# Tail of the last chunk: output projection reordered by row tile, final norm of the last two row tiles split into halves across ACT and DVE

A Trainium2 kernel in raw Bass, reviewed for correctness before it was run.

## The reference

~~~python
import math
import jax, jax.numpy as jnp
from jax import lax
import numpy as np
D_MODEL = 1024
BATCH = 1
SEQ = 2048
DEPTH = 1
W_A = D_MODEL // 2
CONV_A_WIDTH = 31
DIFF_HEAD_DIM = 64
N_DIFF_HEADS = 4
W_B = N_DIFF_HEADS * 2 * DIFF_HEAD_DIM
W_C = D_MODEL // 2
CONV_C_WIDTH = 3
N_BRANCH = 3
Q_BLOCK = 128
NORM_EPS = 1e-6
SUBLN_EPS = 1e-5
SPLIT_SIZES = (W_A, W_A, W_A,
               W_B, W_B, W_B, W_B,
               W_C, W_C, W_C, W_C,
               N_BRANCH * D_MODEL)
N_IN = sum(SPLIT_SIZES)
SPLIT_IDX = tuple(int(i) for i in np.cumsum(SPLIT_SIZES)[:-1])
kernel_name = "hybrid_conformer_diffattn_shortconv_gated"
def rmsnorm(x, g, eps=NORM_EPS):
    xf = x.astype(jnp.float32)
    y = xf * lax.rsqrt(jnp.mean(xf * xf, axis=-1, keepdims=True) + eps)
    return (y * g.astype(jnp.float32)).astype(x.dtype)
def layernorm(x, g, b, eps=NORM_EPS):
    xf = x.astype(jnp.float32)
    mu = jnp.mean(xf, axis=-1, keepdims=True)
    var = jnp.mean(jnp.square(xf - mu), axis=-1, keepdims=True)
    y = (xf - mu) * lax.rsqrt(var + eps)
    return (y * g.astype(jnp.float32) + b.astype(jnp.float32)).astype(x.dtype)
def causal_depthwise_conv(u, w):
    k, c = w.shape
    return lax.conv_general_dilated(
        u, w[:, None, :].astype(u.dtype), window_strides=(1,), padding=[(k - 1, 0)],
        dimension_numbers=("NWC", "WIO", "NWC"), feature_group_count=c)
def diff_attention(q, k, v, lam):
    b, s, h, _, dh = q.shape
    nb = s // Q_BLOCK
    qf = q.astype(jnp.float32) * (dh ** -0.5)
    kf = k.astype(jnp.float32)
    vf = v.astype(jnp.float32)
    q_blocks = jnp.moveaxis(qf.reshape(b, nb, Q_BLOCK, h, 2, dh), 1, 0)
    starts = jnp.arange(nb, dtype=jnp.int32) * Q_BLOCK
    kpos = jnp.arange(s, dtype=jnp.int32)
    def one_block(args):
        qb, start = args
        scores = jnp.einsum("bqhmd,bkhmd->bhmqk", qb, kf)
        qpos = start + jnp.arange(Q_BLOCK, dtype=jnp.int32)
        causal = kpos[None, :] <= qpos[:, None]
        scores = jnp.where(causal, scores, -jnp.inf)
        p = jax.nn.softmax(scores, axis=-1)
        a = p[:, :, 0] - lam * p[:, :, 1]
        return jnp.einsum("bhqk,bkhe->bqhe", a, vf)
    o = lax.map(one_block, (q_blocks, starts))
    return jnp.moveaxis(o, 0, 1).reshape(b, s, h, 2 * dh)
def setup_inputs(seed: int = 0) -> dict:
    key = jax.random.key(seed)
    ks = jax.random.split(key, 20)
    f32 = jnp.float32
    nrm = lambda k, shape, scale: jax.random.normal(k, shape, f32) * scale
    return {
        "x": jax.random.normal(ks[0], (BATCH, SEQ, D_MODEL), f32),
        "norm_g": 1.0 + nrm(ks[1], (DEPTH, D_MODEL), 0.05),
        "w_in": nrm(ks[2], (DEPTH, D_MODEL, N_IN), D_MODEL ** -0.5),
        "gate_b": nrm(ks[3], (DEPTH, N_BRANCH * D_MODEL), 0.02),
        "conv_a_w": nrm(ks[4], (DEPTH, CONV_A_WIDTH, W_A), CONV_A_WIDTH ** -0.5),
        "conv_a_b": nrm(ks[5], (DEPTH, W_A), 0.02),
        "ln_a_g": 1.0 + nrm(ks[6], (DEPTH, W_A), 0.05),
        "ln_a_b": nrm(ks[7], (DEPTH, W_A), 0.02),
        "w_a_out": nrm(ks[8], (DEPTH, W_A, D_MODEL), W_A ** -0.5),
        "lam_q1": nrm(ks[9], (DEPTH, DIFF_HEAD_DIM), 0.1),
        "lam_k1": nrm(ks[10], (DEPTH, DIFF_HEAD_DIM), 0.1),
        "lam_q2": nrm(ks[11], (DEPTH, DIFF_HEAD_DIM), 0.1),
        "lam_k2": nrm(ks[12], (DEPTH, DIFF_HEAD_DIM), 0.1),
        "subln_g": 1.0 + nrm(ks[13], (DEPTH, 2 * DIFF_HEAD_DIM), 0.05),
        "w_b_out": nrm(ks[14], (DEPTH, W_B, D_MODEL), W_B ** -0.5),
        "conv_c_w": nrm(ks[15], (DEPTH, CONV_C_WIDTH, W_C), CONV_C_WIDTH ** -0.5),
        "w_c_out": nrm(ks[16], (DEPTH, W_C, D_MODEL), W_C ** -0.5),
        "w_o": nrm(ks[17], (DEPTH, D_MODEL, D_MODEL), D_MODEL ** -0.5),
        "final_g": 1.0 + nrm(ks[18], (D_MODEL,), 0.05),
    }
def reference(x, norm_g, w_in, gate_b, conv_a_w, conv_a_b, ln_a_g, ln_a_b, w_a_out,
              lam_q1, lam_k1, lam_q2, lam_k2, subln_g, w_b_out, conv_c_w, w_c_out,
              w_o, final_g):
    b, s, _ = x.shape
    for l in range(DEPTH):
        h = rmsnorm(x, norm_g[l])
        proj = h @ w_in[l].astype(h.dtype)
        (a_val, a_gate, a_z, q, k, v, b_z,
         c_b, c_c, c_x, c_z, gates) = jnp.split(proj, SPLIT_IDX, axis=-1)
        u = a_val * jax.nn.sigmoid(a_gate)
        u = causal_depthwise_conv(u, conv_a_w[l]) + conv_a_b[l].astype(u.dtype)
        u = jax.nn.silu(layernorm(u, ln_a_g[l], ln_a_b[l]))
        y_a = (u * jax.nn.silu(a_z)) @ w_a_out[l].astype(u.dtype)
        lam_init = 0.8 - 0.6 * math.exp(-0.3 * l)
        lam = (jnp.exp(jnp.sum(lam_q1[l].astype(jnp.float32) * lam_k1[l].astype(jnp.float32)))
               - jnp.exp(jnp.sum(lam_q2[l].astype(jnp.float32) * lam_k2[l].astype(jnp.float32)))
               + lam_init)
        qh = q.reshape(b, s, N_DIFF_HEADS, 2, DIFF_HEAD_DIM)
        kh = k.reshape(b, s, N_DIFF_HEADS, 2, DIFF_HEAD_DIM)
        vh = v.reshape(b, s, N_DIFF_HEADS, 2 * DIFF_HEAD_DIM)
        o = diff_attention(qh, kh, vh, lam)
        o = rmsnorm(o, subln_g[l], SUBLN_EPS) * (1.0 - lam_init)
        o = o.reshape(b, s, W_B).astype(x.dtype)
        y_b = (o * jax.nn.silu(b_z)) @ w_b_out[l].astype(o.dtype)
        yc = c_b * causal_depthwise_conv(c_c * c_x, conv_c_w[l])
        y_c = (yc * jax.nn.silu(c_z)) @ w_c_out[l].astype(yc.dtype)
        g = jax.nn.sigmoid(gates + gate_b[l].astype(gates.dtype)).reshape(b, s, N_BRANCH, D_MODEL)
        merged = g[:, :, 0] * y_a + g[:, :, 1] * y_b + g[:, :, 2] * y_c
        x = x + merged @ w_o[l].astype(merged.dtype)
    return rmsnorm(x, final_g)
_drawn_inputs = setup_inputs
def setup_inputs(seed=0):
    import zlib
    import numpy as np
    out = dict(_drawn_inputs(seed))
    spreads = {}
    factors = {'gate_b': 8.0,
     'conv_a_b': 8.0,
     'ln_a_g': 5.205,
     'ln_a_b': 24.757,
     'lam_q1': 30.025,
     'lam_k1': 44.299,
     'lam_k2': 34.584,
     'subln_g': 4.714,
     'lam_q2': 8.0}
    for name, (base, spread) in spreads.items():
        noise = np.random.default_rng([zlib.crc32(name.encode()), seed]).standard_normal(out[name].shape)
        drawn = base * np.exp(spread * noise) if base else spread * noise
        out[name] = __import__('jax').numpy.asarray(drawn.astype(out[name].dtype))
    for name, factor in factors.items():
        out[name] = (out[name] * factor).astype(out[name].dtype)
    return out
~~~

## The kernel before

This version passed the check below.

Parts that the change does not touch are left out, as marked.

~~~python
from contextlib import ExitStack
import concourse.bass as bass
from concourse import mybir
import numpy as np
F32 = mybir.dt.float32
F32R = mybir.dt.float32r
ALU = mybir.AluOpType
ACT = mybir.ActivationFunctionType
AX = mybir.AxisListType
P = 128
D = 1024
SEQ = 2048
CHUNK = 512
NCHUNK = SEQ // CHUNK
NT = CHUNK // P
KT = D // P
H = 4
KB = 4
TAPS_A = 31
TAPS_C = 3
HALO_A = TAPS_A - 1
HALO_C = TAPS_C - 1
HEAD_TILES = 11
Q_, K_, AG, AV, V_, AZ, CC_, BZ, CX, CB, CZ = range(HEAD_TILES)
M_OUT = 8
NORM_EPS = 1e-6
SUBLN_EPS = 1e-5
LAM_INIT = 0.8 - 0.6 * 1.0
MASKED = -(2.0 ** 100)
FLT_MAX = float(np.finfo(np.float32).max)
OMAX = 2.0 ** 64
OSCALE = 2.0 ** -4
QSCALE = 0.125
COL_CW = 0
COL_CB = COL_CW + H * TAPS_A
COL_LG = COL_CB + H
COL_LB = COL_LG + H
COL_CC = COL_LB + H
COL_GB = COL_CC + H * TAPS_C
COL_SG = COL_GB + 3 * M_OUT
COL_NG = COL_SG + 1
COLS = COL_NG + KT
W_SLOTS = 3
W_GA = H * HEAD_TILES
W_MID = W_GA + M_OUT
W_YA = W_MID + 3 * M_OUT
W_FIN = W_YA + M_OUT // 2
WO_T = 8
W_CHUNK = W_FIN + WO_T
PARTS = 6
FIN_SIGNALS = WO_T + 3
SPAN = PARTS * W_CHUNK
END = SPAN * NCHUNK
HEAD_STEPS = PARTS * HEAD_TILES
G_GA = H * HEAD_TILES
G_MID = G_GA + M_OUT
G_YA = G_MID + 4 * M_OUT
G_CHUNK = G_YA + M_OUT
BANK_CHUNK = G_CHUNK // 2
# ... lines 60 to 108 left out
SCORE_AT = 17
SCORE_SPAN = 55
MAX_LAG = (1, 1, 1, 1)
EXP_LAG = (2, 2, 2, 2)
MAX_ODD = (-15, -5, -3, -1)
EXP_ODD = (-14, -4, -1, -1)
WDIFF_LAG = (3, 3, 3, 3)
WEXP_LAG = (4, 4, 4, 4)
SUM_LAG = (5, 5, 5, 5)
SCALE_LAG = (6, 6, 4, 6)
COMB_LAG = (8, 7, 7, 7)
TURN_LAG = (12, 11, 10, 10)
TURN_GAP = (8, 6, 4, 3)
HI_LAG = (0, 0, 0, -1)
LO_LAG = (1, 1, 1, 0)
PV_LAG = (4, 4, 4, 4)
OCOPY_LAG = (5, 5, 5, 5)
CLAMP_LAG = (6, 6, 6, 6)
OSQ_LAG = (7, 7, 7, 7)
OSUM_LAG = (10, 10, 10, 9)
OVAR_LAG = (11, 11, 11, 10)
OPOW_LAG = (11, 11, 11, 11)
OSCALE_LAG = (13, 13, 13, 12)
STORE_LAG = (0, 14, 14, 13)
BACK_LAG = (0, 24, 24, 24)
ZB_LAG = (0, 32, 32, 32)
ZBHI_LAG = (0, 33, 33, 33)
ZBLO_LAG = (0, 34, 34, 34)
DIRECT_SPREAD = (19, 15, 15, 15)
DIRECT_ZB = (19, 16, 16, 16)
DIRECT_HI = (20, 17, 17, 17)
DIRECT_LO = (21, 18, 18, 18)
Q_LO_AT = 3
K_LO_AT = 1
Z_AT = 1
VTURN_AT = 42
VHI_AT = 43
VLO_AT = 44
ZCHI_AT = 69
ZCLO_AT = 70
LN_AT = (408, 408, 408, 414)
LN_CENTER_AT = 2
LN_SQ_AT = 3
LN_ADD_AT = 5
LN_VAR_AT = 10
LN_POW_AT = 10
LN_SPREAD_AT = 13
LN_APPLY_AT = 15
LN_TANH_AT = 18
LN_PROD_AT = 21
ZA_HI_AT = 23
ZA_LO_AT = 24
X_LOAD_AT = (436, 440)
XN_AT = (452, 444, 444, 0)
XS_AT = (468, 460, 460, 0)
XT_LOADS = 4
XT_LOAD_AT = (459, 451, 451, 0)
XT_LOAD_STEP = 6
XRES_STEP = 4
XT_AT = (469, 461, 461, 0)
XT_STEP = 5
XT_HI = 1
XT_LO = 2
GATE_END = PARTS * (W_GA + 1)
MID_STEPS = 3 * PARTS
MID_AT = PARTS * W_MID
YA_AT = PARTS * W_YA
FIN_AT = PARTS * W_FIN
# ... lines 177 to 185 left out
UNITS = [unit_table(c) for c in range(NCHUNK)]
# ... lines 187 to 201 left out
TURNED = [turned_table(c) for c in range(NCHUNK)]
# ... lines 203 to 206 left out
SPARE = 14
# ... lines 208 to 217 left out
STORES = (2 * H - 1) * (NCHUNK - 1)
# ... lines 219 to 238 left out
HEAD_TAPS = (58, 46, 24, 0)
HEADS_FROM = 40
HEADS_TO = 264
AFTER_FROM = 268
DVE_SPLITS = 44
DVE_SPLIT_AT = 3
OPENING_LAG = 2
OPENING = [(r, k - OPENING_LAG * r) for k in range(KT + OPENING_LAG) for r in range(2)
# ... lines 247 to 260 left out
ROOMS = [room_table(c) for c in range(NCHUNK)]
TAPS = [tap_table(c) for c in range(NCHUNK)]
# ... lines 263 to 276 left out
TURN = turn_table()
LAST_O = [TURN["s", c, H - 1, 1] for c in range(NCHUNK)]
def build(nc, x, x_t, w_stream, cols, final_g, lam_v, out, kd, vd, ws, rs):
    with ExitStack() as ctx:
        def sb(name, shape, dt=F32):
            return ctx.enter_context(nc.sbuf_tensor(name, shape, dt))
        def psum(name, shape):
            return ctx.enter_context(nc.psum_tensor(name, shape, F32))
        def sem(name):
            return ctx.enter_context(nc.semaphore(name))
        hT = sb("hT", [P, 2, KT, CHUNK], F32R)
        KM = sb("KM", [P, 2, SEQ], F32R)
        VM = sb("VM", [P, SEQ // P, 2 * P], F32R)
        mTh = KM[:, :, :].rearrange("p m (k n) -> p (m k) n", n=CHUNK)
        mTl = VM[:, :, :].rearrange("p (m k) n -> p m (k n)", m=M_OUT)
        PX = sb("PX", [P, 2, KB, 2, CHUNK])
        xres = PX[:, 1, :, :, :].rearrange("p t m n -> p t (m n)")
        ZA = sb("ZA", [P, 2, KB, CHUNK], F32R)
        QM = ZA[:, 0, 0:2, :]
        AT = ZA[:, 1, :, :].rearrange("p (u a) n -> p u a n", u=2)
        ZB = sb("ZB", [P, 2, KB, CHUNK], F32R)
        ZC = sb("ZC", [P, 2, KB, CHUNK], F32R)
        Wraw = sb("Wraw", [P, 2, D])
        Wp = sb("Wp", [P, W_SLOTS, 2, D], F32R)
        SZA = sb("SZA", [P, H, CHUNK])
        UC = sb("UC", [P, H, CHUNK])
        UA = sb("UA", [P, H * (HALO_A + CHUNK)])
        U4 = UA[:, :].rearrange("p (h n) -> p h n", h=H)
        AS = UA[:, 0:H * CHUNK].rearrange("p (h n) -> p h n", h=H)
        ffull = UA[:, D:2 * D]
        V2 = sb("V2", [P, HALO_C + CHUNK])
        VT = V2[:, 0:CHUNK]
        ACCS = sb("ACCS", [P, 2, CHUNK])
        ACC, ACC2 = ACCS[:, 0, :], ACCS[:, 1, :]
        junk = ACCS[:, :, :].rearrange("p a n -> p (a n)")
        CT = sb("CT", [P, CHUNK])
        lamt = CT[:, 0:256].rearrange("p (a n) -> p a n", n=64)
        Y = sb("Y", [P, CHUNK])
        TG = sb("TG", [P, 2, CHUNK])
        SZB = sb("SZB", [P, CHUNK])
        LT = [SZB[:, :], Y[:, :], ACC2, VT]
# ... lines 318 to 339 left out
        PJ = [psum(f"PJ{b}", [P, CHUNK]) for b in range(2)]
        SC = [psum(f"SC{b}", [P, 2, CHUNK]) for b in range(2)]
        TB = psum("TB", [P, CHUNK])
        OB = psum("OB", [P, CHUNK])
        FIRST_BANKS = [OB, SC[1][:, 1, :]]
        FIN_BANKS = [[SC[0][:, 0, :], SC[0][:, 1, :], SC[1][:, 0, :], SC[1][:, 1, :]],
# ... lines 346 to 368 left out
        osum_done, ovar_ready, opow_done, on_ready, o_spread, zf_ready = (
            sem("osum_done"), sem("ovar_ready"), sem("opow_done"), sem("on_ready"), sem("o_spread"), sem("zf_ready"))
        o_copied, gate_copied, scale_stored = sem("o_copied"), sem("gate_copied"), sem("scale_stored")
        scale_loaded = sem("scale_loaded")
        zb_hi, zb_lo = sem("zb_hi"), sem("zb_lo")
        zcf_ready, zc_hi, zc_lo = sem("zcf_ready"), sem("zc_hi"), sem("zc_lo")
        conv_done, ln_sum, ln_mean, ln_d, ln_sq, ln_sqsum, var_done = (
            sem("conv_done"), sem("ln_sum"), sem("ln_mean"), sem("ln_d"), sem("ln_sq"), sem("ln_sqsum"), sem("var_done"))
        ln_var, ln_pow, ln_diag, ln_bcast, ln_n, ln_tanh = (
            sem("ln_var"), sem("ln_pow"), sem("ln_diag"), sem("ln_bcast"), sem("ln_n"), sem("ln_tanh"))
        zaf_ready, za_hi, za_lo = sem("zaf_ready"), sem("za_hi"), sem("za_lo")
        s_ready, acc_ready, mt_hi, mt_lo = sem("s_ready"), sem("acc_ready"), sem("mt_hi"), sem("mt_lo")
        xsq_done, xvar_ready, xpow_done, x_diag_ready = (
            sem("xsq_done"), sem("xvar_ready"), sem("xpow_done"), sem("x_diag_ready"))
        x_spread_done, h_full, h_hi, h_lo = sem("x_spread_done"), sem("h_full"), sem("h_hi"), sem("h_lo")
        rsq_done, rvar_ready, rpow_done, row_ready = (
            sem("rsq_done"), sem("rvar_ready"), sem("rpow_done"), sem("row_ready"))
        const_pool = sem("const_pool")
        lam_dot, lam_exp = sem("lam_dot"), sem("lam_exp")
        dve_step = sem("dve_step")
        def room(r):
            return PX[:, r // (2 * KB), r // 2 % KB, r % 2, :]
        def probs(c, h, t, j, m):
            return room(ROOMS[c][0][h, t, j, m][0])
        def room_free(eng, done):
            if done is not None:
                eng.wait_ge(comb_done if done[0] == "comb" else t_done, done[1])
        def pair_rooms(c):
            if c > 0:
                return [Wraw[:, 0, k * 2 * P:(k + 1) * 2 * P] for k in range(4)]
            return [room(SPARE + k // 2)[:, k % 2 * 2 * P:(k % 2 + 1) * 2 * P] for k in range(4)]
        OV = Wraw[:, 1, 0:2 * P]
# ... lines 401 to 403 left out
        def merged(m):
            return PX[:, 1, m % 4, m // 4, :]
        def xrow(t):
            return (SZA if t < 2 else UC)[:, 2 * (t % 2):2 * (t % 2) + 2, :].rearrange("p a n -> p (a n)")
        xdiag = SZB
# ... lines 409 to 415 left out
        def weight_used(eng, c, i):
            if i < W_FIN:
                eng.wait_ge(group_done, G_CHUNK * c + last_group(i) + 1)
            elif i < W_CHUNK - 1:
                eng.wait_ge(fin_done, FIN_SIGNALS * c + i - W_FIN + 1)
            else:
                eng.wait_ge(fin_done, FIN_SIGNALS * (c + 1))
        block = ctx.enter_context(nc.Block())
        @block.sync
        def _(sp):
# ... lines 426 to 428 left out
            def store_split(w):
                k = w % W_SLOTS
                sp.wait_ge(w_lo, w + 1)
                sp.dma_start(ws[w, :, :, :], Wp[:, k, :, :].bitcast(F32)).then_inc(w_stored[k], 16)
            def load_split(c, i):
                k, before = weight_slot(c, i), W_CHUNK * c + i - W_SLOTS
# ... lines 435 to 437 left out
                if c == 1:
                    sp.wait_ge(w_stored[i % W_SLOTS], 16 * (i // W_SLOTS + 1))
                sp.dma_start(Wp[:, k, :, :].bitcast(F32), ws[i, :, :, :]).then_inc(w_back[k], 16)
            def load_x(c, t):
                if t < 2:
                    wait(sp, zaf_ready, H * c)
                else:
                    wait(sp, za_lo, H * c)
                sp.dma_start(xrow(t), x[0, c * CHUNK + t * P:c * CHUNK + (t + 1) * P, :]).then_inc(x_loaded[t], 16)
            def load_xt(c, q):
                n = KT // XT_LOADS
# ... lines 449 to 459 left out
            def load_keys(c, h, j):
                if h == 0:
                    sp.wait_ge(fin_done, FIN_SIGNALS * c)
                    sp.wait_ge(k_stored, 16 * H * c)
                else:
# ... lines 465 to 467 left out
            def load_values(c, h, j):
                if h == 0:
                    sp.wait_ge(fin_done, FIN_SIGNALS * c)
                    sp.wait_ge(v_stored, 16 * H * c)
                else:
# ... lines 473 to 480 left out
            def store_values(c, h):
                sp.wait_ge(tb_free, TURN["v", c, h] + 1)
                sp.dma_start(vd[h, :, NT * c:NT * (c + 1), :],
                             VM[:, NT * c:NT * (c + 1), :].bitcast(F32)).then_inc(v_stored, 16)
            def store_rows(c, t):
                sp.wait_ge(row_ready, NT * c + t + 1)
                sp.dma_start(out[0, c * CHUNK + t * P:c * CHUNK + (t + 1) * P, :], xres[:, t, :]
                             ).then_inc(out_stored, 16)
            for t in range(NT):
                load_x(0, t)
# ... lines 491 to 501 left out
            for c in range(NCHUNK):
                for p in range(SPAN):
# ... lines 504 to 535 left out
                    if p == LN_AT[c] + LN_POW_AT + 1:
                        sp.wait_ge(var_done, c + 1)
                        sp.dma_start(ffull, final_g[0:1, :].to_broadcast([P, D])).then_inc(f_loaded, 16)
                    if c < NCHUNK - 1:
                        if p == X_LOAD_AT[0]:
                            load_x(c + 1, 0)
                            load_x(c + 1, 1)
                        if p == X_LOAD_AT[1]:
                            load_x(c + 1, 2)
                            load_x(c + 1, 3)
                        for q in range(XT_LOADS):
                            if p == XT_LOAD_AT[c] + XT_LOAD_STEP * q:
                                load_xt(c + 1, q)
                    for t in range(NT):
                        if p == FIN_AT + 5 + XRES_STEP * t:
                            load_xres(c, t)
            for t in range(NT):
                store_rows(NCHUNK - 1, t)
            sp.wait_ge(out_stored, 16 * NT * NCHUNK)
            sp.wait_ge(k_stored, 16 * H * (NCHUNK - 1))
            sp.wait_ge(scale_stored, 16 * STORES)
            sp.wait_ge(v_stored, 16 * H * (NCHUNK - 1))
        @block.tensor
        def _(pe):
            def weight_ready(c, i):
                if c == 0:
                    pe.wait_ge(w_lo, i + 1)
                else:
                    k, w = weight_slot(c, i), W_CHUNK * c + i
                    pe.wait_ge(w_back[k], 16 * (w // W_SLOTS - (W_CHUNK - 1 - k) // W_SLOTS))
            def project(c, r, i, ktiles, rhs, lo, hi, off=0):
                slot = weight_slot(c, i)
                for n in range(lo, hi):
                    k, q = divmod(n, 3)
# ... lines 570 to 572 left out
                if hi == 3 * ktiles:
                    mm.then_inc(group_done, 1)
            def free_bank(c, r):
                if r == 1:
                    wait(pe, fin_freed, 8 * c)
                if c > 0 or r > 3:
                    wait(pe, pj_free[bank(r)], bank_use(c, r))
            def opening_part(p):
                for n in range(4 * p, 4 * p + 4):
# ... lines 582 to 587 left out
                    project(0, r, r, KT, hT, 3 * k + q, 3 * k + q + 1)
            def row_part(c, r, i, part):
                if part == 0:
                    weight_ready(c, i)
                    free_bank(c, r)
                project(c, r, i, KT, hT, 4 * part, 4 * part + 4)
            def y_part(c, m, g, i, part, off):
                r = y_group(m, g)
                if part == 0:
                    weight_ready(c, i)
                    free_bank(c, r)
                    if m == 0 and g == 1:
                        pe.wait_ge(zb_lo, 2 * H * (c + 1))
                    if m == 0 and g == 2:
                        pe.wait_ge(zc_lo, H * (c + 1))
                    if m == 0 and g == 0:
                        pe.wait_ge(za_lo, H * (c + 1))
                project(c, r, i, KB, (ZA, ZB, ZC)[g], 4 * part, 4 * part + 4, off)
            def fin_part(c, i, part):
                half, w = i // 4, W_FIN + i
                if part == 0:
                    weight_ready(c, w)
                    if half == 0:
                        pe.wait_ge(mt_lo, M_OUT * c + 2 * (i + 1))
                    if i == 0:
                        for k in range(2):
                            pe.wait_ge(sc_free[k], units_before(c + 1) // 2)
                    if i == 4:
                        pe.wait_ge(ln_var, c + 1)
                        pe.wait_ge(pj_free[0], BANK_CHUNK * (c + 1))
                for n in range(4 * part, 4 * part + 4):
                    t, kk, q = n // 6, n // 3 % 2, n % 3
                    k = 2 * (i % 4) + kk
                    if i == 4 and n in (12, 18):
                        pe.wait_ge(fin_freed, 8 * c + t - 1)
                    mm = pe.matmul(FIN_BANKS[half][t], (mTl if q == 1 else mTh)[:, k, t * P:(t + 1) * P],
                                   Wp[:, weight_slot(c, w), 1 if q == 2 else 0, kk * CHUNK:(kk + 1) * CHUNK],
                                   start=(k == 0 and q == 0), stop=(k == KT - 1 and q == 2))
                    if n % PARTS == PARTS - 1 and (i == WO_T - 1 or t == NT - 1):
                        mm.then_inc(fin_done, 1)
            def spread_scales(c):
                if c > 0:
                    pe.wait_ge(tb_free, LAST_O[c - 1] + 1)
                    pe.wait_ge(ln_n, H * c)
                for t in range(NT):
                    pe.wait_ge(x_diag_ready, NT * c + t + 1)
                    mm = pe.matmul(TB[:, t * P:(t + 1) * P], onesf[:, :], xdiag[:, t * P:(t + 1) * P],
                                   start=True, stop=True)
                mm.then_inc(x_spread_done, 1)
            def scores(c, h, t, j):
                pair = [(t, j), divmod(t * (c + 1) + j + 1, c + 1)]
                if t == 0 and j == 0:
                    for r in (head_group(h, K_), head_group(h, Q_)):
                        pe.wait_ge(pj_free[bank(r)], bank_use(c, r) + 1)
                    wait(pe, fin_freed, 8 * c)
                for t, j in pair:
                    if t == 0 and j < c:
                        pe.wait_ge(k_loaded[j], 16 * (loads_before(c, h, j) + 1))
                    wait(pe, sc_free[score_slot(c, h, t, j)], score_use(c, h, t, j))
                for t, j in pair:
                    k, w = score_slot(c, h, t, j), width(c, t, j)
                    for n, (ql, kl) in enumerate(((0, 0), (0, 1), (1, 0))):
                        for m in range(2):
                            rows = slice(64 * m, 64 * m + 64)
                            mm = pe.matmul(SC[k][:, m, 0:w], QM[rows, ql, t * P:(t + 1) * P],
                                           KM[rows, kl, j * CHUNK:j * CHUNK + w], start=(n == 0),
                                           stop=(n == 2))
                    mm.then_inc(qk_done, 1)
            def turn_a(c, h, q, j, g):
                pe.wait_ge(comb_done, unit(c, h, 2 * q + 1, j) + 1)
                wait(pe, tb_free, TURN["u", c, h, q, j, g])
                for n, (b, i) in enumerate(turned_blocks(c, q, j, g)):
                    mm = pe.transpose(TB[:, n * P:(n + 1) * P],
                                      probs(c, h, 2 * q + i, j, 0)[:, b * P:(b + 1) * P], identf[:, :])
                mm.then_inc(t_done, 1)
            def times_v(c, h, q, j, g):
                n = pair_at(c, h, q)
# ... lines 665 to 667 left out
                if first:
                    wait(pe, ob_free, n)
                    if h == 0 and q == 0:
                        wait(pe, fin_freed, 8 * c)
                    if q == 0:
                        pe.wait_ge(tb_free, TURN["v", c, h] + 1)
# ... lines 674 to 683 left out
                pe.matmul(O2[:, 0, d1], lo1, AT[:, u % 2, 0, a1], start=False, stop=False)
                pe.matmul(O2[:, 0, :], lo, AT[:, u % 2, 0, a0], start=False, stop=last).then_inc(pv_done, 1)
            def sum_squares(c, h, q):
                squares = pair_rooms(c)[1]
                pe.wait_ge(osq_done, pair_at(c, h, q) + 1)
                wait(pe, tb_free, TURN["o", c, h, q])
                for i in range(2):
                    mm = pe.matmul(TB[:, i:i + 1], squares[:, i * P:(i + 1) * P], onesf[:, 0:1], start=True, stop=True)
                mm.then_inc(osum_done, 1)
            def spread_o(c, h, q):
                pe.wait_ge(on_ready, pair_at(c, h, q) + 1)
                wait(pe, tb_free, TURN["s", c, h, q])
                for i in range(2):
                    mm = pe.transpose(TB[:, i * P:(i + 1) * P], ost[:, 5, i:i + 1].to_broadcast([P, P]), identf[:, :])
                mm.then_inc(o_spread, 1)
            def turn_values(c, h):
                r = head_group(h, V_)
                pe.wait_ge(pj_free[bank(r)], bank_use(c, r) + 1)
                wait(pe, tb_free, TURN["v", c, h])
                for b in range(NT):
                    mm = pe.transpose(TB[:, b * P:(b + 1) * P], VT[:, b * P:(b + 1) * P], identf[:, :])
                mm.then_inc(v_turned, 1)
            def ln_means(c):
                pe.wait_ge(ln_sum, c + 1)
                pe.wait_ge(tb_free, LAST_O[c] + 1)
                pe.matmul(TB[:, :], onesn[:, :], Y[:, :], start=True, stop=True).then_inc(ln_mean, 1)
            def ln_vars(c):
                pe.wait_ge(ln_sqsum, 3 * (c + 1))
                pe.wait_ge(ob_free, 2 * H * (c + 1))
                for t in range(NT):
                    mm = pe.matmul(OB[:, t:t + 1], AS[:, 0, t * P:(t + 1) * P], onesn[:, 0:1], start=True, stop=True)
                mm.then_inc(var_done, 1)
            def ln_spread(c):
                pe.wait_ge(ln_diag, c + 1)
# ... lines 718 to 721 left out
            for c in range(NCHUNK):
                if c > 0:
                    pe.wait_ge(h_lo, KT * (c + 1))
                for p in range(SPAN):
                    for h in range(H):
# ... lines 727 to 762 left out
        def _(act):
# ... lines 764 to 847 left out
            def turned_hi(c, h, q, j, g):
# ... lines 849 to 851 left out
                if h == 0 and q == 0 and j == 0:
                    wait(act, group_done, G_CHUNK * c)
                act.activation(AT[:, u % 2, 0, 0:w], TB[:, 0:w], ACT.Copy).then_inc(at_hi, 1)
            def o_copy(c, h, q):
                n, r = pair_at(c, h, q), head_group(h, BZ)
                wait(act, zf_ready, n)
                act.wait_ge(pj_free[bank(r)], bank_use(c, r) + 1)
                act.activation(pair_rooms(c)[2], SZB[:, 2 * P * q:2 * P * (q + 1)], ACT.Copy).then_inc(gate_copied, 1)
                act.wait_ge(pv_done, turned(c, h, q, c, q) + 1)
                act.activation(pair_rooms(c)[0], O2[:, 0, :], ACT.Copy).then_inc(o_copied, 1)
            def o_square(c, h, q):
                squares = pair_rooms(c)[1]
                act.wait_ge(o_ready, pair_at(c, h, q) + 1)
                act.activation(squares, squares, ACT.Square, scale=OSCALE).then_inc(osq_done, 1)
            def store_scales(c, h, q):
                act.wait_ge(on_ready, pair_at(c, h, q) + 1)
# ... lines 868 to 874 left out
            def zb_hi_pair(c, h, q):
                act.wait_ge(zf_ready, pair_at(c, h, q) + 1)
                if q == 0 and h == 0:
                    wait(act, group_done, G_CHUNK * c)
                act.activation(ZB[:, 0, h, 2 * P * q:2 * P * (q + 1)], pair_rooms(c)[3], ACT.Copy).then_inc(zb_hi, 1)
            def zc_hi_part(c, h):
                act.wait_ge(zcf_ready, head_at(c, h) + 1)
                if h == 0:
                    wait(act, group_done, G_CHUNK * c)
                act.activation(ZC[:, 0, h, :], CT[:, :], ACT.Copy).then_inc(zc_hi, 1)
            def gate(c, m, g):
                r = gate_group(m, g)
# ... lines 887 to 897 left out
            def ln_square(c, h):
                act.wait_ge(ln_d, H * c + h + 1)
                act.activation(AS[:, h, :], UC[:, h, :], ACT.Square).then_inc(ln_sq, 1)
            def ln_tanh_part(c, h):
                act.wait_ge(ln_n, H * c + h + 1)
                if h == 0:
                    act.wait_ge(zc_lo, H * (c + 1))
                    act.wait_ge(zb_lo, 2 * H * (c + 1))
                act.activation(LT[h], UC[:, h, :], ACT.Tanh, scale=0.5).then_inc(ln_tanh, 1)
            def za_hi_part(c, h):
                act.wait_ge(zaf_ready, H * c + h + 1)
                act.activation(ZA[:, 0, h, :], UC[:, h, :], ACT.Copy).then_inc(za_hi, 1)
            def merged_hi(c, m):
                act.wait_ge(acc_ready, M_OUT * c + m + 1)
                if m == 0 and c < NCHUNK - 1:
                    act.wait_ge(k_stored, 16 * H * (c + 1))
                act.activation(mTh[:, m, :], merged(m), ACT.Copy, scale=0.5).then_inc(mt_hi, 1)
            def row_square(c, t):
                act.wait_ge(fin_freed, 8 * c + NT + t + 1)
                wait(act, rsq_done, NT * c + t)
                act.activation(junk, xres[:, t, :], ACT.Square, accum_out=rst[:, 0, t:t + 1]).then_inc(rsq_done, 1)
            for t in range(NT):
                x_square(0, t)
# ... lines 921 to 975 left out
                    for h in range(H):
                        if p == LN_AT[c] + LN_SQ_AT + h:
                            ln_square(c, h)
                        if p == LN_AT[c] + LN_TANH_AT + h:
                            ln_tanh_part(c, h)
                        if p == LN_AT[c] + ZA_HI_AT + 2 * h:
                            za_hi_part(c, h)
                    for t in range(NT):
                        if c > 0 and p == 1 + t:
                            row_square(c - 1, t)
                        if c + 1 < NCHUNK and p == XN_AT[c] + 2 * t:
                            x_square(c + 1, t)
                    k, r = divmod(p - XT_AT[c] - XT_HI, XT_STEP)
                    if c + 1 < NCHUNK and r == 0 and 0 <= k < KT:
                        x_hi(c + 1, k)
            for t in range(NT):
                row_square(NCHUNK - 1, t)
        @block.gpsimd
        def _(pool):
            def split_lo(w):
                k = w % W_SLOTS
                pool.wait_ge(w_hi, w + 1)
                pool.tensor_tensor(Wp[:, k, 1, :], Wraw[:, w % 2, :], Wp[:, k, 0, :].bitcast(F32),
                                   ALU.subtract).then_inc(w_lo, 1)
            def x_power(c, t):
                pool.wait_ge(xvar_ready, NT * c + t + 1)
                pool.tensor_tensor(xst[:, 4, t:t + 1], xst[:, 2, t:t + 1], nhalf[:, 0:1], ALU.pow).then_inc(xpow_done, 1)
            def row_power(c, t):
                pool.wait_ge(rvar_ready, NT * c + t + 1)
                pool.tensor_tensor(rst[:, 4, t:t + 1], rst[:, 2, t:t + 1], nhalf[:, 0:1], ALU.pow).then_inc(rpow_done, 1)
            def o_power(c, h, q):
                pool.wait_ge(ovar_ready, pair_at(c, h, q) + 1)
# ... lines 1008 to 1019 left out
            def za_lo_part(c, h):
                pool.wait_ge(za_hi, H * c + h + 1)
                pool.tensor_tensor(ZA[:, 1, h, :], UC[:, h, :], ZA[:, 0, h, :].bitcast(F32),
                                   ALU.subtract).then_inc(za_lo, 1)
            pool.memset(identf[:, :], 0.0).then_inc(const_pool, 1)
            pool.memset(onesf[:, :], 1.0).then_inc(const_pool, 1)
# ... lines 1026 to 1063 left out
        def _(dve):
            steps = {"n": 0}
            tap_done = {}
            def step(ins):
                ins.then_inc(dve_step, 1)
                steps["n"] += 1
                dve.wait_ge(dve_step, steps["n"])
            def clamp(st, t, ready):
                step(dve.tensor_scalar(st[:, 1, t:t + 1], st[:, 0, t:t + 1], 1.0 / D, NORM_EPS, ALU.mult, ALU.add))
                dve.tensor_scalar(st[:, 3, t:t + 1], st[:, 1, t:t + 1], FLT_MAX, None, ALU.is_le)
                dve.tensor_scalar(st[:, 2, t:t + 1], st[:, 1, t:t + 1], FLT_MAX, None, ALU.min).then_inc(ready, 1)
            def split_lo(w):
                k = w % W_SLOTS
# ... lines 1077 to 1099 left out
            def x_lo(c, k):
                dve.wait_ge(h_full, KT * c + k + 1)
                dve.wait_ge(h_hi, KT * c + k + 1)
                dve.tensor_tensor(hT[:, 1, k, :], xt(c, k), hT[:, 0, k, :].bitcast(F32),
                                  ALU.subtract).then_inc(h_lo, 1)
# ... lines 1105 to 1113 left out
            def weight_diff(c, h, t):
                J = c + 1
# ... lines 1116 to 1121 left out
            def scale_factors(c, h, t):
                J = c + 1
# ... lines 1124 to 1205 left out
            def tile(c, h, idx):
# ... lines 1207 to 1219 left out
                elif idx == AV:
# ... lines 1221 to 1223 left out
                    dve.scalar_tensor_tensor(out=U4[:, h, HALO_A:], in0=TG[:, 1, :], scalar=1.0, in1=src[:, :],
                                             op0=ALU.add, op1=ALU.mult).then_inc(pj_free[b], 1)
                    dve.wait_ge(pj_free[b], use + 1)
                    dve.tensor_scalar(haloA[:, h, :], U4[:, h, CHUNK:CHUNK + HALO_A], 1.0, None, ALU.mult)
                elif idx == AZ:
                    dve.scalar_tensor_tensor(out=SZA[:, h, :], in0=TG[:, 1, :], scalar=1.0, in1=src[:, :],
                                             op0=ALU.add, op1=ALU.mult).then_inc(pj_free[b], 1)
                elif idx == CC_:
                    wait(dve, zc_lo, head_at(c, h))
# ... lines 1233 to 1250 left out
                elif idx == CZ:
                    dve.scalar_tensor_tensor(out=CT[:, :], in0=TG[:, 0, :], scalar=1.0, in1=src[:, :],
                                             op0=ALU.add, op1=ALU.mult).then_inc(pj_free[b], 1)
                    dve.wait_ge(pj_free[b], use + 1)
                    dve.scalar_tensor_tensor(out=CT[:, :], in0=Y[:, :], scalar=0.5, in1=CT[:, :],
                                             op0=ALU.mult, op1=ALU.mult).then_inc(zcf_ready, 1)
            def conv_tap(c, h, k):
# ... lines 1258 to 1272 left out
                if k == TAPS_A - 1:
                    dve.wait_ge(dve_step, tap_done[k])
                    dve.tensor_tensor(UC[:, h, :], ACC, ACC2, ALU.add).then_inc(conv_done, 1)
                    if h >= 2:
                        sum_heads(c, h)
# ... lines 1278 to 1292 left out
            def ln_add_square(c, h):
                dve.wait_ge(ln_sq, H * c + h + 1)
                wait(dve, ln_sqsum, 3 * c + h - 1)
                dve.tensor_tensor(AS[:, 0, :], AS[:, 0, :], AS[:, h, :], ALU.add).then_inc(ln_sqsum, 1)
            def ln_clamp(c):
                dve.wait_ge(var_done, c + 1)
                step(dve.tensor_scalar(lnst[:, 0, :], OB[:, 0:NT], NORM_EPS, None, ALU.add))
                dve.tensor_scalar(lnst[:, 2, :], lnst[:, 0, :], FLT_MAX, None, ALU.is_le)
                dve.tensor_scalar(lnst[:, 1, :], lnst[:, 0, :], FLT_MAX, None, ALU.min).then_inc(ln_var, 1)
            def ln_scale(c):
                dve.wait_ge(ln_pow, c + 1)
# ... lines 1304 to 1308 left out
            def ln_apply(c, h):
# ... lines 1310 to 1313 left out
                dve.tensor_scalar(UC[:, h, :], UC[:, h, :], col[:, COL_LG + h:COL_LG + h + 1],
                                  col[:, COL_LB + h:COL_LB + h + 1], ALU.mult, ALU.add).then_inc(ln_n, 1)
            def ln_product(c, h):
                dve.wait_ge(ln_tanh, H * c + h + 1)
# ... lines 1318 to 1322 left out
            def product(c, m, g):
# ... lines 1324 to 1338 left out
                dve.scalar_tensor_tensor(out=dst, in0=gate_src, scalar=1.0, in1=PJ[b][:, :],
                                         op0=ALU.add, op1=ALU.mult).then_inc(pj_free[b], 1)
                if g != 1:
                    dve.wait_ge(pj_free[b], bank_use(c, r) + 1)
                    if g == 2:
                        y = y_group(m, 1)
                        dve.wait_ge(pj_free[bank(y)], bank_use(c, y) + 1)
                    dve.tensor_tensor(merged(m), merged(m), CT[:, :], ALU.add).then_inc(
                        acc_ready if g == 0 else s_ready, 1)
            def merged_lo(c, m):
                if m == 0 and c < NCHUNK - 1:
                    dve.wait_ge(v_stored, 16 * H * (c + 1))
                dve.wait_ge(mt_hi, M_OUT * c + m + 1)
                dve.scalar_tensor_tensor(out=mTl[:, m, :], in0=merged(m), scalar=0.5, in1=mTh[:, m, :].bitcast(F32),
                                         op0=ALU.mult, op1=ALU.subtract).then_inc(mt_lo, 1)
            def add_rows(c, half, t):
                dve.wait_ge(fin_done, FIN_SIGNALS * c + (4 if half == 0 else WO_T + t))
                if half == 0:
                    dve.wait_ge(xres_loaded[t], 16 * (c + 1))
                dst = xres[:, t, half * CHUNK:(half + 1) * CHUNK]
                dve.tensor_tensor(dst, dst, FIN_BANKS[half][t], ALU.add).then_inc(fin_freed, 1)
            def row_clamp(c, t):
                dve.wait_ge(rsq_done, NT * c + t + 1)
                clamp(rst, t, rvar_ready)
            def row_scale(c, t):
                if t == 0:
                    dve.wait_ge(f_loaded, 16 * (c + 1))
                dve.wait_ge(rpow_done, NT * c + t + 1)
                dve.wait_ge(rvar_ready, NT * c + t + 1)
                step(dve.tensor_tensor(rst[:, 5, t:t + 1], rst[:, 4, t:t + 1], rst[:, 3, t:t + 1], ALU.mult))
                dve.scalar_tensor_tensor(out=xres[:, t, :], in0=xres[:, t, :], scalar=rst[:, 5, t:t + 1],
                                         in1=ffull, op0=ALU.mult, op1=ALU.mult).then_inc(row_ready, 1)
            x_clamp(0, 0)
            for t in range(1, NT):
# ... lines 1373 to 1465 left out
                            row_clamp(c - 1, t)
                        if c > 0 and p == 4 + t:
                            row_scale(c - 1, t)
                        if c + 1 < NCHUNK and p == XN_AT[c] + 2 * t + 1:
                            x_clamp(c + 1, t)
                        if c + 1 < NCHUNK and p == XN_AT[c] + 2 * t + 4:
                            x_diag(c + 1, t)
                        if p == FIN_AT + 25:
                            add_rows(c, 0, t)
                    k, r = divmod(p - XT_AT[c], XT_STEP)
                    if c + 1 < NCHUNK and r == 0 and 0 <= k < KT:
                        x_full(c + 1, k)
                    k, r = divmod(p - XT_AT[c] - XT_LO, XT_STEP)
                    if c + 1 < NCHUNK and r == 0 and 0 <= k < KT:
                        x_lo(c + 1, k)
            for n in range(NT + 2):
                if n < NT:
                    add_rows(NCHUNK - 1, 1, n)
                if n > 0 and n <= NT:
                    row_clamp(NCHUNK - 1, n - 1)
                if n > 1:
                    row_scale(NCHUNK - 1, n - 2)
def pack_weights(w_in, w_a, w_b, w_c, w_o):
    tiles = []
    def in_tile(c0):
        return w_in[:, c0:c0 + P].reshape(KT, P, P).transpose(1, 0, 2).reshape(P, D)
    def y_tile(w, m):
        return w[:, m * P:(m + 1) * P].reshape(KB, P, P).transpose(1, 0, 2).reshape(P, KB * P)
    a_val, a_gate, a_z, q, k, v, b_z, c_b, c_c, c_x, c_z, gates = [512 * i for i in range(12)]
    for h in range(H):
        for c0 in (q, k, a_gate, a_val, v, a_z, c_c, b_z, c_x, c_b, c_z):
            tiles.append(in_tile(c0 + h * P))
    for m in range(M_OUT):
        tiles.append(in_tile(gates + m * P))
    for m in range(M_OUT):
        tiles.append(in_tile(gates + D + m * P))
        tiles.append(in_tile(gates + 2 * D + m * P))
# ... lines 1503 to 1518 left out
def kernel(**inputs):
# ... lines 1520 to 1531 left out
    args = [nc.dram_tensor(k, a.shape, F32, kind="ExternalInput").ap() for k, a in arrays.items()]
    args.append(nc.dram_tensor("out", (1, SEQ, D), F32, kind="ExternalOutput").ap())
    kd = nc.dram_tensor("keys", (H, P, 2, SEQ), F32, kind="Internal").ap()
    vd = nc.dram_tensor("values", (H, P, SEQ // P, 2 * P), F32, kind="Internal").ap()
    ws = nc.dram_tensor("split_weights", (W_CHUNK, P, 2, D), F32, kind="Internal").ap()
    rs = nc.dram_tensor("output_scales", (STORES, 2, P), F32, kind="Internal").ap()
# ... lines 1538 to 1541 left out
~~~

## The change

The change shortens the serial tail after the last output-projection matmul. In the last chunk, the final two `w_o` tiles are consumed row tile by row tile, so each row tile's sum finishes early and its add and norm can overlap the remaining matmuls. For row tiles 2 and 3, the first 512 columns are squared and multiplied by `final_g` ahead of time. ACT then applies the row factor to that half while DVE scales the other half, and SP stores each half as it becomes ready.

~~~diff
--- before.py
+++ after.py
@@ -380,8 +380,9 @@
         s_ready, acc_ready, mt_hi, mt_lo = sem("s_ready"), sem("acc_ready"), sem("mt_hi"), sem("mt_lo")
         xsq_done, xvar_ready, xpow_done, x_diag_ready = (
             sem("xsq_done"), sem("xvar_ready"), sem("xpow_done"), sem("x_diag_ready"))
         x_spread_done, h_full, h_hi, h_lo = sem("x_spread_done"), sem("h_full"), sem("h_hi"), sem("h_lo")
+        half_square, factor_ready, half_scaled = sem("half_square"), sem("factor_ready"), sem("half_scaled")
         rsq_done, rvar_ready, rpow_done, row_ready = (
             sem("rsq_done"), sem("rvar_ready"), sem("rpow_done"), sem("row_ready"))
         const_pool = sem("const_pool")
         lam_dot, lam_exp = sem("lam_dot"), sem("lam_exp")
@@ -548,11 +549,18 @@
                                 load_xt(c + 1, q)
                     for t in range(NT):
                         if p == FIN_AT + 5 + XRES_STEP * t:
                             load_xres(c, t)
-            for t in range(NT):
-                store_rows(NCHUNK - 1, t)
-            sp.wait_ge(out_stored, 16 * NT * NCHUNK)
+            c = NCHUNK - 1
+            for t in (0, 1):
+                store_rows(c, t)
+            for t in (2, 3):
+                rows = out[0, c * CHUNK + t * P:c * CHUNK + (t + 1) * P, :]
+                sp.wait_ge(half_scaled, t - 1)
+                sp.dma_start(rows[:, 0:CHUNK], xres[:, t, 0:CHUNK]).then_inc(out_stored, 16)
+                sp.wait_ge(row_ready, NT * c + t + 1)
+                sp.dma_start(rows[:, CHUNK:D], xres[:, t, CHUNK:D]).then_inc(out_stored, 16)
+            sp.wait_ge(out_stored, 16 * (NT * NCHUNK + 2))
             sp.wait_ge(k_stored, 16 * H * (NCHUNK - 1))
             sp.wait_ge(scale_stored, 16 * STORES)
             sp.wait_ge(v_stored, 16 * H * (NCHUNK - 1))
         @block.tensor
@@ -604,8 +612,11 @@
                         pe.wait_ge(za_lo, H * (c + 1))
                 project(c, r, i, KB, (ZA, ZB, ZC)[g], 4 * part, 4 * part + 4, off)
             def fin_part(c, i, part):
                 half, w = i // 4, W_FIN + i
+                if c == NCHUNK - 1 and i >= WO_T - 2:
+                    last_rows_part(c, i, part)
+                    return
                 if part == 0:
                     weight_ready(c, w)
                     if half == 0:
                         pe.wait_ge(mt_lo, M_OUT * c + 2 * (i + 1))
@@ -623,8 +634,19 @@
                     mm = pe.matmul(FIN_BANKS[half][t], (mTl if q == 1 else mTh)[:, k, t * P:(t + 1) * P],
                                    Wp[:, weight_slot(c, w), 1 if q == 2 else 0, kk * CHUNK:(kk + 1) * CHUNK],
                                    start=(k == 0 and q == 0), stop=(k == KT - 1 and q == 2))
                     if n % PARTS == PARTS - 1 and (i == WO_T - 1 or t == NT - 1):
+                        mm.then_inc(fin_done, 1)
+            def last_rows_part(c, i, part):
+                for n in range(24 * (i - WO_T + 2) + 4 * part, 24 * (i - WO_T + 2) + 4 * part + 4):
+                    t, a, kk, q = n // 12, n // 6 % 2, n // 3 % 2, n % 3
+                    k, w = KT - 4 + 2 * a + kk, W_FIN + WO_T - 2 + a
+                    if n in (0, 6):
+                        weight_ready(c, w)
+                    mm = pe.matmul(FIN_BANKS[1][t], (mTl if q == 1 else mTh)[:, k, t * P:(t + 1) * P],
+                                   Wp[:, weight_slot(c, w), 1 if q == 2 else 0, kk * CHUNK:(kk + 1) * CHUNK],
+                                   start=False, stop=(k == KT - 1 and q == 2))
+                    if n % 12 == 11:
                         mm.then_inc(fin_done, 1)
             def spread_scales(c):
                 if c > 0:
                     pe.wait_ge(tb_free, LAST_O[c - 1] + 1)
@@ -987,10 +1009,25 @@
                             x_square(c + 1, t)
                     k, r = divmod(p - XT_AT[c] - XT_HI, XT_STEP)
                     if c + 1 < NCHUNK and r == 0 and 0 <= k < KT:
                         x_hi(c + 1, k)
-            for t in range(NT):
-                row_square(NCHUNK - 1, t)
+            c = NCHUNK - 1
+            for t in (2, 3):
+                act.wait_ge(fin_freed, 8 * c + NT)
+                act.activation(ACCS[:, t - 2, :], xres[:, t, 0:CHUNK], ACT.Square, accum_out=xst[:, 0, t:t + 1]
+                               ).then_inc(half_square, 1)
+            act.wait_ge(half_square, 2)
+            for t in (0, 1):
+                row_square(c, t)
+            for t in (2, 3):
+                act.wait_ge(rsq_done, NT * c + t)
+                act.wait_ge(fin_freed, 8 * c + NT + t + 1)
+                act.activation(junk[:, CHUNK:D], xres[:, t, CHUNK:D], ACT.Square, accum_out=rst[:, 0, t:t + 1]
+                               ).then_inc(rsq_done, 1)
+            for t in (2, 3):
+                act.wait_ge(factor_ready, t - 1)
+                act.activation(xres[:, t, 0:CHUNK], xrow(t)[:, 0:CHUNK], ACT.Copy, scale=rst[:, 5, t:t + 1]
+                               ).then_inc(half_scaled, 1)
         @block.gpsimd
         def _(pool):
             def split_lo(w):
                 k = w % W_SLOTS
@@ -1351,9 +1388,9 @@
                 dve.wait_ge(mt_hi, M_OUT * c + m + 1)
                 dve.scalar_tensor_tensor(out=mTl[:, m, :], in0=merged(m), scalar=0.5, in1=mTh[:, m, :].bitcast(F32),
                                          op0=ALU.mult, op1=ALU.subtract).then_inc(mt_lo, 1)
             def add_rows(c, half, t):
-                dve.wait_ge(fin_done, FIN_SIGNALS * c + (4 if half == 0 else WO_T + t))
+                dve.wait_ge(fin_done, FIN_SIGNALS * c + (4 if half == 0 else WO_T - (c == NCHUNK - 1) + t))
                 if half == 0:
                     dve.wait_ge(xres_loaded[t], 16 * (c + 1))
                 dst = xres[:, t, half * CHUNK:(half + 1) * CHUNK]
                 dve.tensor_tensor(dst, dst, FIN_BANKS[half][t], ALU.add).then_inc(fin_freed, 1)
@@ -1477,15 +1514,42 @@
                         x_full(c + 1, k)
                     k, r = divmod(p - XT_AT[c] - XT_LO, XT_STEP)
                     if c + 1 < NCHUNK and r == 0 and 0 <= k < KT:
                         x_lo(c + 1, k)
-            for n in range(NT + 2):
-                if n < NT:
-                    add_rows(NCHUNK - 1, 1, n)
-                if n > 0 and n <= NT:
-                    row_clamp(NCHUNK - 1, n - 1)
-                if n > 1:
-                    row_scale(NCHUNK - 1, n - 2)
+            c = NCHUNK - 1
+            def last_clamp(t):
+                dve.wait_ge(rsq_done, NT * c + t + 1)
+                step(dve.scalar_tensor_tensor(out=rst[:, 1, t:t + 1], in0=rst[:, 0, t:t + 1], scalar=1.0 / D,
+                                              in1=xst[:, 1, t:t + 1], op0=ALU.mult, op1=ALU.add))
+                dve.tensor_scalar(rst[:, 3, t:t + 1], rst[:, 1, t:t + 1], FLT_MAX, None, ALU.is_le)
+                dve.tensor_scalar(rst[:, 2, t:t + 1], rst[:, 1, t:t + 1], FLT_MAX, None, ALU.min).then_inc(rvar_ready, 1)
+            def last_scale(t):
+                dve.wait_ge(rpow_done, NT * c + t + 1)
+                dve.wait_ge(rvar_ready, NT * c + t + 1)
+                dve.tensor_tensor(rst[:, 5, t:t + 1], rst[:, 4, t:t + 1], rst[:, 3, t:t + 1], ALU.mult
+                                  ).then_inc(factor_ready, 1)
+                dve.wait_ge(factor_ready, t - 1)
+                dve.scalar_tensor_tensor(out=xres[:, t, CHUNK:D], in0=xres[:, t, CHUNK:D], scalar=rst[:, 5, t:t + 1],
+                                         in1=ffull[:, CHUNK:D], op0=ALU.mult, op1=ALU.mult).then_inc(row_ready, 1)
+            dve.wait_ge(f_loaded, 16 * (c + 1))
+            dve.wait_ge(za_lo, H * (c + 1))
+            dve.wait_ge(fin_freed, 8 * c + NT)
+            dve.wait_ge(half_square, 2)
+            for t in (2, 3):
+                dve.tensor_tensor(xrow(t)[:, 0:CHUNK], xres[:, t, 0:CHUNK], ffull[:, 0:CHUNK], ALU.mult)
+                dve.tensor_scalar(xst[:, 1, t:t + 1], xst[:, 0, t:t + 1], 1.0 / D, NORM_EPS, ALU.mult, ALU.add)
+            add_rows(c, 1, 0)
+            row_clamp(c, 0)
+            add_rows(c, 1, 1)
+            row_scale(c, 0)
+            row_clamp(c, 1)
+            add_rows(c, 1, 2)
+            row_scale(c, 1)
+            last_clamp(2)
+            add_rows(c, 1, 3)
+            last_scale(2)
+            last_clamp(3)
+            last_scale(3)
 def pack_weights(w_in, w_a, w_b, w_c, w_o):
     tiles = []
     def in_tile(c0):
         return w_in[:, c0:c0 + P].reshape(KT, P, P).transpose(1, 0, 2).reshape(P, D)
~~~

## The check

The check is the build for the chip, then a run in the instruction-level simulator with its race detector on. The run must end, and the outputs must be finite and agree with the reference within bounds. The ways it can end:

A. it passes
B. a data race: two accesses to the same memory (SBUF, PSUM or DRAM) that nothing orders, a PSUM bank conflict among them
C. a semaphore race: a wait that different increments can meet, or an increment or clear that is not ordered with a wait and can change what the wait sees
D. deadlock or hang: instructions wait on each other for ever, whether the build finds the cycle, the simulator stops, or the run times out
E. NaN or inf turns up in an output or on the way
F. wrong values: finite, but they differ from the reference by more than the check allows
G. a read of memory that was never written or still holds another tile's data, or an access out of bounds
H. the build refuses the kernel: no space, an operand or instruction that the hardware rules do not allow, or a check of the builder such as low-precision accumulation
I. the chip stops the program with an error

## The review, before the run

**`fin_done` counts.** For c = 3, tiles i = 0..5 give one signal each, taking the count from 33 to 39. `last_rows_part` signals at `n % 12 == 11`, giving 40, 41, 42 and 43. `add_rows` waits for 33 + 8 - 1 + t, which is 40..43, so it matches. The chunk now ends at 43 rather than 44. The visible waits on `FIN_SIGNALS * (c + 1)` release a slot or buffer for later work, and nothing follows chunk 3.

**Matmul coverage.** n runs over 0..23 for i = 6 and 24..47 for i = 7. With t = n//12, a = n//6%2 and kk = n//3%2, each t receives k = 4..7 with three passes. Tile `W_FIN + 6 + a` is the right one for each k. `start=False` is correct because k = 0 ran at i = 4. The four `FIN_BANKS[1]` entries must each be a full bank, so DVE reads bank t while PE writes bank t + 1.

**Weights.** Tiles 86 and 87 must be resident together, and `W_SLOTS` is 3. PE now needs tile 87 at n = 6. Its slot held tile 84, released by `fin_done` ≥ 38, which is i = 4's signal. There is no cycle.

**`ACCS` / `junk`.** ACT's early squares write it after `fin_freed` ≥ 28. That is the fourth half-0 add of chunk 3, at `FIN_AT + 25`, later in DVE order than the convolution and `ln_product`. The `half_square` wait for 2 precedes `row_square(c, 0)`, which overwrites the whole area. The `rsq_done` waits for 14 and 15 order the last two squares.

**`xst` columns.** The last normal user is `x_clamp(3, t)`, in chunk 2. ACT writes row 0, and DVE reads it after `half_square` ≥ 2. DVE's write of `xst[:, 1, t]` has no increment of its own. It is ordered before `last_clamp` through the later `fin_freed` increment, ACT's square and `rsq_done`. The kernel already relies on the same in-order completion for `rst[:, 3]`.

**`UC` reused through `xrow(2)` and `xrow(3)`.** `dve.wait_ge(za_lo, H * (c + 1))` covers Pool's reads, and ACT's reads through `za_hi`. No x load follows in chunk 3. ACT reads it after `factor_ready`, which a later DVE instruction raises.

**`ffull`.** `f_loaded` ≥ 64 is waited on before first use.

**`xres`.**
- Both early readers wait for `fin_freed` 28.
- ACT overwrites the first half only after `factor_ready`, behind DVE's read and its own square.
- DVE overwrites the second half after `rsq_done` 15 or 16, so ACT has finished reading it.
- The two halves are disjoint.

**Statistics chain.** `rvar_ready` reaches 13..16 and `rpow_done` follows in Pool. `factor_ready` reaches 1 and 2, and `row_ready` 13..16.

**Deadlock walk.** ACT's squares of t = 0..3 need `fin_freed` 29..32. DVE issues each add before the clamp that needs the matching square. `add_rows(c, 1, 3)` comes before `last_scale(2)`, so ACT's square of row 3 cannot block the copies.

**Stores.** 14 whole rows and 4 halves make 18 DMAs, equal to `NT * NCHUNK + 2`. The half-row destinations are interleaved in DRAM but do not share bytes.

**Numerics.** sum1/D + (sum0/D + eps) is the same mean as before. (x·g)·r differs from (x·r)·g only in rounding. The `FLT_MAX` clamp and mask are kept.

**Operands.** `ACT.Copy` with `scale=rst[:, 5, t:t + 1]` uses a per-partition scale. The Trainium skill's "ScalarE: Activation LUTs" allows scale as an immediate or a [128,1] pointer. is unlike the visible Copy calls, which use an immediate or no scale, so among the calls shown this form is the least exercised.

Least trust: the reuse of `UC`, `ACCS` and `xst` as scratch in the tail, because part of their users is not shown. The visible waits close each one.

A 88%, B 4%, C 1%, D 2%, E 1%, F 1%, G 1%, H 2%, I 0%.

Forecast: A.

## The result

The version passed the check. It also gave the right result on a Trainium2 chip.

## An earlier try

An earlier version of this change failed with a data race:

~~~text
RaceCondition: Single-core race (core 0)
WRITE(ACCS) without proper synchronization with prior op WRITE(ACCS) which is Activation instruction #1296, but this WRITE is only synchronized with Activation instructions through #1295.
Prior Instruction I-17126 : ACT Activation wait:S[fin_freed]>=28 out=[dt.float32@ACCS_set:[[1024, 128], [1, 512]], dt.float32@xst_set+2:[[24, 128], [1, 1]]] in=[dt.float32@PX_set+6144:[[8192, 128], [1, 512]], 0, 1, 0] func=ActivationFunctionType.Square  update:S[half_square]++1
Current Instruction I-17128 : ACT Activation wait:S[fin_freed]>=28 out=[dt.float32@ACCS_set:[[1024, 128], [1, 512]], dt.float32@xst_set+3:[[24, 128], [1, 1]]] in=[dt.float32@PX_set+7168:[[8192, 128], [1, 512]], 0, 1, 0] func=ActivationFunctionType.Square  update:S[half_square]++1
~~~

From that version to this one:

~~~diff
--- before.py
+++ after.py
@@ -1007,23 +1007,25 @@
                             row_square(c - 1, t)
                         if c + 1 < NCHUNK and p == XN_AT[c] + 2 * t:
                             x_square(c + 1, t)
                     k, r = divmod(p - XT_AT[c] - XT_HI, XT_STEP)
                     if c + 1 < NCHUNK and r == 0 and 0 <= k < KT:
                         x_hi(c + 1, k)
             c = NCHUNK - 1
             for t in (2, 3):
                 act.wait_ge(fin_freed, 8 * c + NT)
-                act.activation(junk[:, 0:CHUNK], xres[:, t, 0:CHUNK], ACT.Square, accum_out=xst[:, 0, t:t + 1]
+                act.activation(ACCS[:, t - 2, :], xres[:, t, 0:CHUNK], ACT.Square, accum_out=xst[:, 0, t:t + 1]
                                ).then_inc(half_square, 1)
+            act.wait_ge(half_square, 2)
             for t in (0, 1):
                 row_square(c, t)
             for t in (2, 3):
+                act.wait_ge(rsq_done, NT * c + t)
                 act.wait_ge(fin_freed, 8 * c + NT + t + 1)
                 act.activation(junk[:, CHUNK:D], xres[:, t, CHUNK:D], ACT.Square, accum_out=rst[:, 0, t:t + 1]
                                ).then_inc(rsq_done, 1)
             for t in (2, 3):
                 act.wait_ge(factor_ready, t - 1)
                 act.activation(xres[:, t, 0:CHUNK], xrow(t)[:, 0:CHUNK], ACT.Copy, scale=rst[:, 5, t:t + 1]
                                ).then_inc(half_scaled, 1)
         @block.gpsimd
         def _(pool):
~~~

## Which parts matter

Each of these was run through the same check:

- the change without its part at lines 552 to 554 (from `for t in range(NT):`) of the kernel before: failed with a data race ("RaceCondition: Single-core race (core 0) / READ(PX) without proper synchronization with prior op WRITE(PX) which is Activation instruction #1302, but this READ is only synchronized with Activation instructions through #1300. The current op is SDMA packets on HWDGE queue of SP (qSPDynamicHW) engines 0,1,2,3,4,5,6,7,8,9,10,11,12,13,14,15 (#580 on engine 0). / Prior Instruction I-17139 : ACT Activation wait:S[factor_ready]>=1 out=[dt.float32@PX_set+6144:[[8192, 128], [1, 512]]] in=[dt.float32@UC_set:[[2048, 128], [1, 512]], 0, dt.float32@rst_set+22:[[24, 12")
- the change without its part at lines 991 to 992 (from `for t in range(NT):`) of the kernel before: deadlocked ("DeadlockException: Deadlock detected! / simulate(): machine quiescent with 18 timeline(s) still parked — deadlock: /   core 0 I-1300: parked on SemWait { wait: SyncWait { sync_type: semaphore, id: 209, ant_name: Some("row_ready"), wait_mode: sem_ge_imm, wait_value: Some(13), wait_reg: None }, receive_overhead_ns: 0 }")
- the change without its part at lines 1355 to 1487 (from `dve.wait_ge(fin_done, FIN_SIGNALS * c + (4 if half == 0 else WO_T + t)`) of the kernel before: deadlocked ("DeadlockException: Deadlock detected! / simulate(): machine quiescent with 15 timeline(s) still parked — deadlock: /   core 0 I-1302: parked on SemWait { wait: SyncWait { sync_type: semaphore, id: 209, ant_name: Some("row_ready"), wait_mode: sem_ge_imm, wait_value: Some(14), wait_reg: None }, receive_overhead_ns: 0 }")

## Why

**Scratch in `ACCS` on ACT.** The earlier try decides this place. It sent both early squares to `junk[:, 0:CHUNK]`, and the detector refused the second write even though both are ACT instructions. Program order on one engine did not count as an order.

This version removes the overlap with `ACCS[:, t - 2, :]`, which gives t = 2 and t = 3 separate halves. It then puts `act.wait_ge(half_square, 2)` before `row_square` overwrites all of `junk`. The last two squares both write `junk[:, CHUNK:D]`. In `act.wait_ge(rsq_done, NT * c + t)`, value 14 puts the first of them after `row_square(c, 1)`, and value 15 puts the second after the first. By the code, ACT's `fin_freed` waits for 29, 31 and 32 imply the same orders through DVE, which waits for `half_square` 2, `rsq_done` 14 and `rsq_done` 15 before the adds that raise those counts. So the disjoint halves are the decisive part of the repair, and the added ACT waits state the other orders directly. No run drops one of them.

**First half of `xres` and its store.** DVE raises `factor_ready` and then scales columns 512 to 1023. ACT starts its Copy on the same `factor_ready`, so `row_ready` says nothing about that Copy. The run with the old stores shows it. The racing write is at `PX_set+6144`, which is 4096 + 2·1024, the first half of row tile 2. SP read it after `row_ready` alone. The new code waits `sp.wait_ge(half_scaled, t - 1)` for the left half and `row_ready` for the right half.

**`half_square` across engines.** In the DVE tail, `dve.wait_ge(half_square, 2)` stands before `add_rows(c, 1, 0)` and `row_scale(c, 0)`. With the old ACT tail nothing increments `half_square`, so DVE stops there. ACT's first `row_square` needs `fin_freed` 29 from the add behind that wait. SP's first `store_rows` needs `row_ready` 13 from the scale behind it. The tool names that last wait; the DVE stop follows from the code. In this version ACT's two early squares need only `fin_freed` 28, from half-0 adds that DVE has already issued, so no cycle forms.

**`fin_done` counts.** Three chunks give 33. Tiles i = 0..5 of the last chunk bring it to 39, and `if n % 12 == 11` gives 40 to 43. The new `WO_T - (c == NCHUNK - 1) + t` waits for exactly 40 to 43. With the old DVE part the waits are 41 to 44, and 44 never comes. In the old loop, trip n = 2 issues `row_scale` for tile 0, so `row_ready` reaches 13. Trip n = 3 stops in `add_rows` for tile 3, ahead of `row_scale` for tile 1. SP then parks on 14, the value in the message.

**Accumulation.** Each t gets k = 4..7 in three passes with `start=False`. The start came at k = 0 in tile i = 4, which still takes the old path. A `start=True` here would have discarded the partial sum (not run).

**Reused `UC` and `xst`.** DVE waits `za_lo` 16 before writing `xrow(t)`. ACT reads that product after `factor_ready`, which a later DVE instruction raises. DVE's `xst[:, 1, t]` has no increment, but it precedes the `fin_freed` increment that ACT's last square needs, and `last_clamp` waits for that square. The detector reported nothing on either; which waits it credited is not shown.

**Numerics.** sum1/D + (sum0/D + eps) is the same mean square up to rounding, and (x·g)·r differs from (x·r)·g by rounding as long as x·g stays in range.

**Not settled.** No run leaves out the matmul reordering, and none shows the margin in the value check or any gain in time. The bank list and part of the scratch users are in omitted lines, so for those the pass is the evidence.

## On a chip

This version gave the right result on a Trainium2 chip; timings and inputs that this run did not meet stay open. Whether the earlier try's unordered ACT writes would do harm on a chip is not shown. The Trainium skill's "VectorE: DVE Perf Modes" reports measured stale reads between neighbouring instructions of one engine without a semaphore, which concerns reads after writes, not two writes.

## The review in hindsight

The forecast was right. Two steps carried it. One was the `fin_done` count of 40 to 43 against the new waits, which the run with the old DVE part confirms: its waits would reach 44. The other was the deadlock walk, which set ACT's squares against the order of DVE's adds and clamps.

The place of least trust was well chosen, since `ACCS` is where the earlier try failed. The treatment there has a gap, though. The review covers the wait before `row_square(c, 0)` and the `rsq_done` waits of 14 and 15. It never asks what orders the two early squares against each other. The answer is `ACCS[:, t - 2, :]`, which makes their outputs disjoint.

The store paragraph counts 18 DMAs but does not say why the left half needs `half_scaled`: `row_ready` comes from DVE and does not cover ACT's Copy. The run with the old stores raced exactly there. The concern about `ACT.Copy` with a per-partition scale is closed by the pass; the racing run's message also shows that instruction built with `rst_set+22` as an operand.

## What to carry to other kernels

When a tail reuses one SBUF scratch buffer for several instructions of the same engine, check each pair of writes: see whether their regions are disjoint or a semaphore wait, direct or through another engine, or an explicit drain covers the earlier write, because program order alone was refused as a race. When a row is split between two engines, check that the consumer of each half is ordered after the engine that writes that half; the other engine's signal does not cover it unless that engine itself waited for the write. When the signalling pattern of a loop changes, recount the total and every wait against it; a wait one above the last increment ended in a deadlock.
